# A change to a kernel

A Trainium2 kernel in Tile. Each change is traced through the code before it is run; then its result is given, and at the end why.

## The inputs

From the reference program:

~~~python
D_MODEL = 1024
BATCH = 1
SEQ = 512
DEPTH = 1
CHUNK = 64
GMLP_GROUPS = 8
GMLP_GROUP_DIM = 64
GMLP_WIDTH = GMLP_GROUPS * GMLP_GROUP_DIM
GMLP_BLOCK = 128
DIFF_HEADS = 8
DIFF_QK_DIM = 64
DIFF_V_DIM = 2 * DIFF_QK_DIM
DIFF_QK_WIDTH = DIFF_HEADS * 2 * DIFF_QK_DIM
DIFF_WIDTH = DIFF_HEADS * DIFF_V_DIM
Q_BLOCK = 128
N_GROUPS = 4
EXPERTS_PER_GROUP = 8
N_EXPERTS = N_GROUPS * EXPERTS_PER_GROUP
EXPERT_TOPK = 2
EXPERT_HIDDEN = 512
DISPATCH_BLOCK = 256
ALPHA = (2.0 * DEPTH) ** 0.25
BETA = (8.0 * DEPTH) ** -0.25
LN_EPS = 1e-5
RMS_EPS = 1e-5
OFF_U = 0
OFF_V = OFF_U + GMLP_WIDTH
OFF_Q = OFF_V + GMLP_WIDTH
OFF_K = OFF_Q + DIFF_QK_WIDTH
OFF_VAL = OFF_K + DIFF_QK_WIDTH
OFF_GA = OFF_VAL + DIFF_WIDTH
OFF_GB = OFF_GA + D_MODEL
IN_WIDTH = OFF_GB + D_MODEL
kernel_name = 'hybrid_gmlp_diffattn_hmoe_deepnorm'
~~~

The reference program's inputs, by name, type and shape:

~~~text
x: float32 [1, 512, 1024]
w_in: float32 [1, 1024, 6144]
b_in: float32 [1, 6144]
sg_ln_g: float32 [1, 512]
sg_ln_b: float32 [1, 512]
sg_w: float32 [1, 8, 128, 128]
sg_b: float32 [1, 8, 128]
w_branch_a: float32 [1, 512, 1024]
lam_q1: float32 [1, 64]
lam_k1: float32 [1, 64]
lam_q2: float32 [1, 64]
lam_k2: float32 [1, 64]
subln_g: float32 [1, 128]
w_branch_b: float32 [1, 1024, 1024]
w_out: float32 [1, 1024, 1024]
ln1_g: float32 [1, 1024]
ln1_b: float32 [1, 1024]
w_group: float32 [1, 1024, 4]
b_group: float32 [1, 4]
w_expert: float32 [1, 1024, 32]
b_expert: float32 [1, 32]
w_gate: float32 [1, 32, 1024, 512]
w_up: float32 [1, 32, 1024, 512]
w_down: float32 [1, 32, 512, 1024]
ln2_g: float32 [1, 1024]
ln2_b: float32 [1, 1024]
~~~

## The kernel

This version passes the check below. Parts that the changes do not touch are left out, as marked.

~~~python
import math
from contextlib import ExitStack
import concourse.bass as bass
import concourse.tile as tile
from concourse import mybir
from concourse.bass import ds
from concourse._compat import with_exitstack
# ... lines 8 to 13 stand in the diff
OP = mybir.AluOpType
AX = mybir.AxisListType.X
PS = bass.MemoryType.PSUM
T = 512
D = 1024
NT = 4
HEADS = 8
E = 32
FF = 512
CAP = 64
ALPHA = 2.0 ** 0.25
LAM_INIT = 0.8 - 0.6 * math.exp(-0.3 * 0)
# ... lines 26 to 31 stand in the diff
@with_exitstack
def hybrid_block(ctx: ExitStack, tc: tile.TileContext, x, w_in, b_in, sg_ln_g, sg_ln_b, sg_w, sg_b,
                 w_branch_a, lam_q1, lam_k1, lam_q2, lam_k2, subln_g, w_branch_b, w_out,
                 ln1_g, ln1_b, w_group, b_group, w_expert, b_expert, w_gate, w_up, w_down,
                 ln2_g, ln2_b, out, dbg=None):
    nc = tc.nc
    dbg = dbg or {}
    V, S, G, P = nc.vector, nc.scalar, nc.gpsimd, nc.tensor
    psum = ctx.enter_context(tc.tile_pool(name="psum", bufs=1, space=PS))
    def bank(tag):
        return psum.tile([128, 512], F32, name="ps_" + tag, tag=tag, bufs=4)
# ... lines 43 to 45 left out
    const = ctx.enter_context(tc.tile_pool(name="const", bufs=1, side="left"))
    ident = const.tile([128, 128], F32, name="ident")
    G.memset(ident, 0.0)
    G.affine_select(out=ident, in_=ident, pattern=[[-1, 128]], compare_op=OP.not_equal, fill=1.0,
                    base=0, channel_multiplier=1)
    eps_c = const.tile([128, 1], F32, name="eps_c")
    G.memset(eps_c, EPS)
    def bcast(pool, src, off, n, name, **kw):
        t = pool.tile([128, n], F32, name=name, **kw)
        G.dma_start(t, dram(src, off, [[0, 128], [1, n]]))
        return t
    RS = const.tile([128, NT, E], F32, name="RS")
    LA = const.tile([128, NT, 40], F32, name="LA")
    M8 = const.tile([128, NT, 2, 8], F32, name="M8")
    O1 = const.tile([128, NT, E], F32, name="O1")
    G.memset(LA, -BIG)
    Wm = const.tile([128, NT, E], F32, name="Wm")
    def mkpool(stack, name, side):
        return stack.enter_context(tc.tile_pool(name=name, bufs=1, side=side, reuse_waits="tile"))
    big = mkpool(ctx, "big", "right")
    def slot(tag, dtype=F32, shape=(128, 4, 512)):
# ... lines 67 to 74 stand in the diff
    g1 = ExitStack()
    gp1 = mkpool(g1, "gp1", "left")
    def split(src, hi, lo):
        S.copy(hi, src)
        V.tensor_sub(lo, src, hi.bitcast(F32))
    wcount = [0]
    def wunit(parts, nsplit=3):
        return wsplit(wload(parts), nsplit)
    def wload(parts):
        raw = big.tile([128, 2, 512], F32, name="wraw", tag="raw", bufs=2)
        c = 0
        for src, row0, ld, col0, n in parts:
            nc.sync.dma_start(raw[:, :, c:c + n], dram(src, row0 * ld + col0, [[ld, 128], [128 * ld, 2], [1, n]]))
            c += n
        return raw
    def wsplit(raw, nsplit=3):
        w = slot(f"W{wcount[0] % nsplit}", F32R, [128, 2] + list(raw.shape[1:]))
        wcount[0] += 1
        split(raw, w[:, 0], w[:, 1])
        return w[:, 0], w[:, 1]
    def mm3(o, lh, ll, rh, rl, first, last):
        P.matmul(o, lhsT=lh, rhs=rh, start=first, stop=False)
        P.matmul(o, lhsT=lh, rhs=rl, start=False, stop=False)
        P.matmul(o, lhsT=ll, rhs=rh, start=False, stop=last)
    for i in range(2):
        big.tile([128, 2, 512], F32, name="wraw", tag="raw", bufs=2)
    W_ = [slot(f"W{i}", F32R) for i in range(3)]
    X = [slot(f"X{i}", F32R) for i in range(4)]
    O = [slot(f"O{i}") for i in range(4)]
    xT = [(X[d // 2][:, 2 * (d % 2)], X[d // 2][:, 2 * (d % 2) + 1]) for d in range(8)]
    oT = []
    def load_x(d):
        t = O[d // 4][:, d % 4].rearrange("p (t c) -> p t c", t=NT)
        nc.sync.dma_start(t, dram(x, d * 128, [[D, 128], [128 * D, NT], [1, 128]]))
        return t
    def transpose_x(d, xs):
        pt = bank("w")
        for t in range(NT):
            P.transpose(pt[:, t * 128:(t + 1) * 128], xs[:, t], ident)
        split(pt, *xT[d])
# ... lines 115 to 122 left out
    qp = mkpool(att, "qp", "left")
    ap = mkpool(att, "ap", "left")
    dist = qp.tile([128, 512], F32, name="dist")
    G.iota(dist, pattern=[[-1, 512]], base=384, channel_multiplier=1, allow_small_or_imprecise_dtypes=True)
    S.activation(dist, dist, AF.Abs)
    G.memset(dist[0:64, 448:512], BIG)
    aT = [(ap.tile([128, n], F32R, name=f"aTh{g}"), ap.tile([128, n], F32R, name=f"aTl{g}"))
          for g, n in ((0, 512), (1, 384), (2, 512))]
    for i in range(2):
        G.memset(aT[2][i][:, 0:128].bitcast(F32), 0.0)
    brow = gp1.tile([49, 128], F32, name="brow")
    G.dma_start(brow[0:48, :], dram(b_in, 0, [[128, 48], [1, 128]]))
    G.dma_start(brow[48:49, :], subln_g)
    bcol = const.tile([128, 49], F32, name="bcol")
    sub8 = const.tile([128, 1], F32, name="sub8")
    def bias_columns():
        pb = bank("w")
        P.transpose(pb[:, :49], brow, ident[:49, :49])
        V.tensor_copy(bcol, pb[:, :49])
        V.tensor_scalar(sub8, bcol[:, 48:49], 1.0 - LAM_INIT, None, op0=OP.mult)
    lam = const.tile([128, 1], F32, name="lam")
    lbuf = ap.tile([128, 512], F32, name="lbuf", tag="e30")
    lq = lbuf[:, 0:256].rearrange("p (i c) -> p i c", i=4)
    for i, src in enumerate((lam_q1, lam_k1, lam_q2, lam_k2)):
        G.dma_start(lq[:, i, :], dram(src, 0, [[0, 128], [1, 64]]))
    def lambda_value():
        lscr, lsum, lexp = lbuf[:, 256:320], lbuf[:, 320:322], lbuf[:, 322:324]
        for i in range(2):
            V.scalar_tensor_tensor(lscr, lq[:, 2 * i], 1.0, lq[:, 2 * i + 1], op0=OP.mult, op1=OP.mult,
                                   accum_out=lsum[:, i:i + 1])
        S.activation(lexp, lsum, AF.Exp)
        V.tensor_scalar(lam, lexp[:, 0:1], lexp[:, 1:2], LAM_INIT, op0=OP.subtract, op1=OP.add)
    def project_qkv(u):
        heads = []
        acc = [bank("acc") for _ in range(4)]
        def prepare(k2):
# ... lines 159 to 162 left out
            raw = wload(parts)
            for i in range(2):
                transpose_x(2 * k2 + i, xs[i])
            return wsplit(raw)
        def project(k2, hi, lo):
            for c in range(4):
                for kk in range(2):
                    k = 2 * k2 + kk
                    cs = slice(c * 128, (c + 1) * 128)
                    mm3(acc[c], hi[:, kk, cs], lo[:, kk, cs], xT[k][0], xT[k][1], k == 0, k == 7)
        with ExitStack() as order:
            if u == 0:
                order.enter_context(tc.manual_schedule())
# ... lines 176 to 182 left out
        for j in range(2):
# ... lines 184 to 190 left out
            for ps, bi, hi, lo in ((acc[j], 8 + h, qh, ql), (acc[2 + j], 16 + h, kh, kl)):
                b = bcol[:, bi:bi + 1]
                S.activation(hi, ps, AF.Identity, bias=b)
                V.scalar_tensor_tensor(lo, ps, b, hi.bitcast(F32), op0=OP.add, op1=OP.subtract)
# ... lines 195 to 205 left out
        raw = [bank("acc" if u else "w") for _ in range(2)]
        for k4 in range(2):
            rw = big.tile([128, 4, 256], F32, name="wraw", tag="raw", bufs=2)
            nc.sync.dma_start(rw, dram(w_in, k4 * 512 * 6144 + OFF_VAL + u * 256, [[6144, 128], [128 * 6144, 4], [1, 256]]))
            hi, lo = wsplit(rw)
            for t in range(NT):
                ts = slice(t * 128, (t + 1) * 128)
                o = raw[t // 2][:, (t % 2) * 256:(t % 2) * 256 + 256]
                for kk in range(4):
# ... lines 215 to 225 left out
    def attend(h, QS, K1, kl, vh, vl):
# ... lines 227 to 231 left out
        at = []
# ... lines 233 to 254 left out
        tiles = []
        for g, n in ((0, 512), (1, 384), (2, 384)):
            pt = bank("w")
# ... lines 258 to 276 left out
        S.copy(o32, po)
        return o32
    def mean_squares(o32):
        pm = bank("w")
        for r in range(2):
            sq = [ap.tile([128, T], F32, name="sq", tag=tag) for tag in ("e30", "e31", "bias", "sq")]
            for c in range(4):
                S.activation(sq[c], o32[4 * r + c], AF.Square)
            for c in range(4):
                P.matmul(pm[32 * c:32 * c + 32, :], lhsT=strip[:, r], rhs=sq[c], start=r == 0, stop=r == 1,
                         skip_group_check=True)
        return pm
    def sublayer_norm(o32, pm):
# ... lines 290 to 294 left out
        G.iota(hw[:, 0].rearrange("p (r c) n -> p r c n", r=2), pattern=[[1, 2], [32, 4], [0, 128]], base=0,
               channel_multiplier=-1, allow_small_or_imprecise_dtypes=True)
        V.tensor_scalar(hw[:, 1], hw[:, 0], -16.0, None, op0=OP.is_equal)
        V.scalar_tensor_tensor(hsel, hw[:, 0], 0.0, hw[:, 1], op0=OP.is_equal, op1=OP.add)
# ... lines 299 to 303 left out
        S.activation(rinv[:, 0], pm, AF.Sqrt, bias=eps_c)
        V.reciprocal(rinv[:, 0], rinv[:, 0])
        S.copy(rms, rinv[:, 0])
        S.activation(rinv[:, 1], rms.bitcast(F32), AF.Copy, scale=low[:, 0:1])
        V.scalar_tensor_tensor(rms, rinv[:, 0], low[:, 1:2], rinv[:, 1], op0=OP.mult, op1=OP.add)
        on = []
        for h in range(HEADS):
            pb = bank("w")
            P.matmul(pb, lhsT=hsel[:, h], rhs=rms, start=True, stop=True)
            on.append(gp.tile([128, T], F32, name="on", bufs=2))
            V.scalar_tensor_tensor(on[h], o32[h], sub8, pb, op0=OP.mult, op1=OP.mult)
            if h % 2:
                O[h // 2] = slot(f"O{h // 2}", F32R)
# ... lines 317 to 326 left out
    for part, dst in ((1, vv), (0, uu)):
        if part == 0:
            pm = mean_squares(o32)
        acc = [bank("acc") for _ in range(NT)]
        buv = bcast(gp1, b_in, part * 512, 512, "buv")
        for k2 in range(4):
            hi, lo = wunit([(w_in, k2 * 256, 6144, part * 512, 512)])
            for t in range(NT):
                ts = slice(t * 128, (t + 1) * 128)
                for kk in range(2):
                    k = 2 * k2 + kk
                    mm3(acc[t], xT[k][0][:, ts], xT[k][1][:, ts], hi[:, kk], lo[:, kk], k == 0, k == 7)
        for t in range(NT):
            V.tensor_tensor(dst[:, t], acc[t], buv, op=OP.add)
            S.activation(dst[:, t], dst[:, t], AF.Gelu)
    att.close()
    late = mkpool(ctx, "late", "right")
    Z = [slot(f"Z{i}", F32R) for i in range(2)]
    zT = [(Z[f // 2][:, 2 * (f % 2)], Z[f // 2][:, 2 * (f % 2) + 1]) for f in range(4)]
    slot("E0")
    gm = ExitStack()
    gp = mkpool(gm, "gp", "left")
# ... lines 349 to 353 left out
    sgg = bcast(gp, sg_ln_g, 0, 512, "sgg")
    sgb = bcast(gp, sg_ln_b, 0, 512, "sgb")
    bsr = gp.tile([8, 128], F32, name="bsr")
    G.dma_start(bsr, sg_b[0])
    pb = bank("w")
    P.transpose(pb[:, :8], bsr, ident[:8, :8])
# ... lines 360 to 365 left out
    for g in range(2):
        pt = bank("w")
        for i in range(4):
            P.transpose(pt[:, i * 128:(i + 1) * 128], wsr[:, 4 * g + i, :], ident)
        th = gp.tile([128, 4, 128], F32R, name=f"wsh{g}")
        tl = gp.tile([128, 4, 128], F32R, name=f"wsl{g}")
        split(pt.rearrange("p (a b) -> p a b", a=4), th, tl)
# ... lines 373 to 375 left out
    def norm_stats(pool, src, nchunk, name):
        st = pool.tile([128, nchunk, 6], F32, name=name + "st", bufs=2)
        for i in range(nchunk):
            V.bn_stats(st[:, i], src[:, i * 512:(i + 1) * 512])
        return norm_finish(pool, st, name)
    def norm_finish(pool, st, name):
        mv = pool.tile([128, 2], F32, name=name + "mv", bufs=2)
        V.bn_aggr(mv, st)
        rstd = pool.tile([128, 1], F32, name=name + "rstd", bufs=2)
        S.activation(rstd, mv[:, 1:2], AF.Sqrt, bias=eps_c)
        V.reciprocal(rstd, rstd)
        return mv[:, 0:1], rstd
    for t in range(NT):
        mean, rstd = norm_stats(gp, vv[:, t], 1, "sg")
        V.scalar_tensor_tensor(vv[:, t], vv[:, t], mean, sgg, op0=OP.subtract, op1=OP.mult)
        V.scalar_tensor_tensor(vv[:, t], vv[:, t], rstd, sgb, op0=OP.mult, op1=OP.add)
        split(vv[:, t], vvh[:, t], vvl[:, t])
    for g in range(8):
        pm = bank("w")
        gs = slice(g * 64, (g + 1) * 64)
        po = pm[:, :256].rearrange("p (n c) -> p n c", n=4)
        mm3(po, wsT[g // 4][0][:, g % 4], wsT[g // 4][1][:, g % 4], vvh[:, :, gs], vvl[:, :, gs], True, True)
        V.scalar_tensor_tensor(vv[:, :, gs], po, bs[:, g:g + 1], uu[:, :, gs], op0=OP.add, op1=OP.mult)
    for f in range(4):
        pt = bank("w")
        for t in range(NT):
            P.transpose(pt[:, t * 128:(t + 1) * 128], vv[:, t, f * 128:(f + 1) * 128], ident)
        split(pt, *zT[f])
# ... lines 404 to 406 left out
            nc.sync.dma_start(dbg["zTl"][f], zT[f][1].bitcast(F32))
    gm.close()
    g1.close()
    late2 = mkpool(ctx, "late2", "right")
    hp = mkpool(ctx, "hp", "left")
    h = [hp.tile([128, D], F32, name=f"h{t}") for t in range(NT)]
    sTp = mkpool(ctx, "sTp", "left")
# ... lines 414 to 424 stand in the diff
        if r < 8:
            return dram((w_gate, w_up)[r // 4], (2 * p * D + 256 * (r % 4) + 128 * kk) * FF,
# ... lines 427 to 440 stand in the diff
        if stream[0] is not None:
            if 9 <= stream[0] < 19:
                load_chunks(stream[0] - 7, stream[0] - 6)
            stream[0] += 1
        return raw
    def fm_product(src, ld, col0, kt, rhs, tag):
        acc = [bank(tag) for _ in range(4)]
        for k2 in range(kt // 2):
            hi, lo = wsplit(load_unit([(src, k2 * 256, ld, col0, 512)]))
            for c in range(4):
                cs = slice(c * 128, (c + 1) * 128)
                for kk in range(2):
                    k = 2 * k2 + kk
                    mm3(acc[c], hi[:, kk, cs], lo[:, kk, cs], rhs[k][0], rhs[k][1], k == 0, k == kt - 1)
        return acc
    desc = const.tile([128, 32], F32, name="desc")
    G.iota(desc, pattern=[[-1, 32]], base=32, channel_multiplier=0, allow_small_or_imprecise_dtypes=True)
    eid = const.tile([128, E], F32, name="eid")
    G.iota(eid, pattern=[[1, E]], base=0, channel_multiplier=0, allow_small_or_imprecise_dtypes=True)
    grp = const.tile([128, E], F32, name="grp")
    G.iota(grp.rearrange("p (g e) -> p g e", g=4), pattern=[[1, 4], [0, 8]], base=0, channel_multiplier=0,
           allow_small_or_imprecise_dtypes=True)
    io1 = const.tile([128, CAP], F32, name="io1")
    G.iota(io1, pattern=[[1, CAP]], base=1, channel_multiplier=0, allow_small_or_imprecise_dtypes=True)
    ones_b = const.tile([128, 128], BF, name="ones_b")
    G.memset(ones_b, 1.0)
    tri = const.tile([128, 128], BF, name="tri")
# ... lines 468 to 476 stand in the diff
           allow_small_or_imprecise_dtypes=True)
    wr = rq.tile([128, 8, 100], F32, name="wr")
    G.memset(wr, 0.0)
    G.dma_start(wr[:, :, 32:36], dram(w_group, 0, [[4, 128], [512, 8], [1, 4]]))
    G.dma_start(wr[:, :, 0:32], dram(w_expert, 0, [[32, 128], [128 * 32, 8], [1, 32]]))
    tmp = rp.tile([128, 2, T], F32, name="tmp", tag="t2")[:, 0]
    gbr, ones_f, br = tmp[0:16, 0:128], tmp[:, 128:256], tmp[:, 256:292]
    G.dma_start(gbr[0:8], dram(ln1_g, 0, [[128, 8], [1, 128]]))
    G.dma_start(gbr[8:16], dram(ln1_b, 0, [[128, 8], [1, 128]]))
# ... lines 486 to 498 stand in the diff
            P.matmul(psc[:, :100], lhsT=ones_f, rhs=wr[:, d], start=d == 0, stop=d == 7)
        V.tensor_copy(rs_, psc[:, 0:36])
        V.tensor_add(rc_, psc[:, 64:100], br)
    for n in range(2):
        if n == 1:
            stream[0] = 0
            load_chunks(0, 2)
            for t in range(NT):
                nc.sync.dma_start(h[t], x[0, t * 128:(t + 1) * 128, :])
        part = [rp.tile([128, 2, T], F32, name=f"part{c}", tag=f"t{c}") for c in range(2)]
        pc = [part[c // 2][:, c % 2] for c in range(4)]
        gate = fm_product(w_in, 6144, OFF_GB + n * 512, 8, xT, "acc")
        for c in range(4):
            S.activation(pc[c], gate[c], AF.Sigmoid, bias=bcol[:, 40 + 4 * n + c:41 + 4 * n + c])
        prod = fm_product(w_branch_b, 1024, n * 512, 8, oT, "w")
        for c in range(4):
            V.tensor_mul(pc[c], pc[c], prod[c])
        if n == 0:
            fold_router()
        prod = fm_product(w_branch_a, 1024, n * 512, 4, zT, "acc")
        gate = fm_product(w_in, 6144, OFF_GA + n * 512, 8, xT, "w")
        sgt = rp.tile([128, 2, T], F32, name="sg", tag="t2")
        for c in range(4):
            sg = sgt[:, c % 2]
            S.activation(sg, gate[c], AF.Sigmoid, bias=bcol[:, 32 + 4 * n + c:33 + 4 * n + c])
            V.tensor_mul(sg, sg, prod[c])
            V.tensor_add(pc[c], pc[c], sg)
# ... lines 526 to 535 stand in the diff
        if v < 8:
            raws[v] = load_unit([(w_out, (v % 4) * 256, 1024, (v // 4) * 512, 512)])
    def w_out_split(v):
        if v < 8:
            if v >= 5:
                ring.append(f"W{wcount[0] % 3}")
            units[v] = wsplit(raws.pop(v))
    def out_proj(acc, v, t):
        hi, lo = units[v]
        ts = slice(t * 128, (t + 1) * 128)
        for kk in range(2):
            k = 2 * (v % 4) + kk
            mm3(acc[t], sT[k][0][:, ts], sT[k][1][:, ts], hi[:, kk], lo[:, kk], k == 0, k == 7)
    def residual(acc, n, t):
        hn = h[t][:, n * 512:(n + 1) * 512]
        V.scalar_tensor_tensor(hn, hn, ALPHA, acc[t], op0=OP.mult, op1=OP.add)
    def stats(n, t):
        V.bn_stats(st1[t][:, n], h[t][:, n * 512:(n + 1) * 512])
    def transposes(n, t):
        pt = bank("acc")
        for i in range(4):
            P.transpose(pt[:, i * 128:(i + 1) * 128], h[t][:, n * 512 + i * 128:n * 512 + (i + 1) * 128], ident)
        if t % 2 == 0:
            hTs[n, t // 2] = rp.tile([128, 2, 4, 128], F32, name="hT", tag=f"t{2 if n else t // 2}")
        hT = hTs[n, t // 2][:, t % 2]
        S.copy(hT, pt.rearrange("p (a b) -> p a b", a=4))
        return hT
    def norm_scalars(pool, st, name):
        mv = pool.tile([128, 2], F32, name=name + "mv", bufs=2)
        V.bn_aggr(mv, st)
        rstd = pool.tile([128, 1], F32, name=name + "rstd", bufs=2)
        S.activation(rstd, mv[:, 1:2], AF.Sqrt, bias=eps_c)
        V.reciprocal(rstd, rstd)
        nb = pool.tile([128, 1], F32, name=name + "nb", bufs=2)
        V.tensor_scalar(nb, mv[:, 0:1], rstd, -1.0, op0=OP.mult, op1=OP.mult)
        return rstd, nb
    def logits_mm(t, hT1):
# ... lines 573 to 579 stand in the diff
        V.scalar_tensor_tensor(L[:, :36], pl[:, :36], rstd, u, op0=OP.mult, op1=OP.add)
        if "L" in dbg:
            nc.sync.dma_start(dbg["L"][t], L[:, :36])
        i8 = rq.tile([128, 2, 8], U32, name="i8", bufs=2)
        M = rq.tile([128, E], F32, name="M", bufs=2)
        V.max(out=m8[:, 0], in_=L[:, 32:40])
        V.max_index(out=i8[:, 0], in_max=m8[:, 0], in_values=L[:, 32:40])
        V.tensor_scalar(M, grp, i8[:, 0, 0:1], -BIG, op0=OP.not_equal, op1=OP.mult)
        V.tensor_add(M, M, L[:, 0:32])
        V.max(out=m8[:, 1], in_=M)
        V.max_index(out=i8[:, 1], in_max=m8[:, 1], in_values=M)
        V.tensor_scalar(o1, eid, i8[:, 1, 0:1], None, op0=OP.is_equal)
        V.scalar_tensor_tensor(sel[:, t], eid, i8[:, 1, 1:2], o1, op0=OP.is_equal, op1=OP.add)
    def rank_mm(t):
        pr = bank("acc")
        for s in range(t):
            P.matmul(pr[:, :E], lhsT=ones_b, rhs=sel[:, s], start=s == 0, stop=False)
        P.matmul(pr[:, :E], lhsT=tri, rhs=sel[:, t], start=t == 0, stop=True)
        return pr
    def rank(t, pr):
# ... lines 600 to 610 stand in the diff
                V.tensor_scalar(xe[:, d], src, g, b, op0=OP.mult, op1=OP.add)
        return xe
    def gather0_mm(pg, t):
        for d in range(8):
            P.matmul(pg[d // 4][:, (d % 4) * 128:(d % 4 + 1) * 128], lhsT=h[t][:, d * 128:(d + 1) * 128],
                     rhs=oh0[:, t], start=d % 4 == 0 and t == 0, stop=t == NT - 1,
                     skip_group_check=True)
    def gate_exps():
        gx = const.tile([128, NT, 8], F32, name="gx")
        V.tensor_tensor(gx[:, :, 0:4], LA[:, :, 32:36], M8[:, :, 0, 0:1].to_broadcast([128, NT, 4]), op=OP.subtract)
        V.tensor_sub(gx[:, :, 4:5], M8[:, :, 1, 1:2], M8[:, :, 1, 0:1])
        S.activation(gx[:, :, 0:5], gx[:, :, 0:5], AF.Exp)
        S.activation(warm, eps_c, AF.Silu)
        return gx
    def gate_weights(gx):
        gs, w1, w2 = [const.tile([128, NT], F32, name=n) for n in ("gs", "w1", "w2")]
        V.tensor_reduce(gs, gx[:, :, 0:4], axis=AX, op=OP.add)
        ex = gx[:, :, 4]
        V.scalar_tensor_tensor(w1, ex, 1.0, gs, op0=OP.add, op1=OP.mult)
        V.reciprocal(w1, w1)
        V.tensor_mul(w2, w1, ex)
        wb = const.tile([128, NT, E], F32, name="wb")
        V.tensor_sub(wb, sel, O1)
        V.tensor_mul(wb, wb, w2[:, :, None].to_broadcast([128, NT, E]))
        V.tensor_mul(O1, O1, w1[:, :, None].to_broadcast([128, NT, E]))
        V.tensor_add(Wm, O1, wb)
# ... lines 637 to 644 stand in the diff
        rstd, nb = norm_scalars(rq, st1[t], "l1")
        u = rq.tile([128, 36], F32, name="u", bufs=2)
        V.scalar_tensor_tensor(u, rs_, nb, rc_, op0=OP.mult, op1=OP.add)
        S.activation(h[t], h[t], AF.Identity, bias=nb, scale=rstd)
        return rstd, u
    for v in range(2):
        w_out_load(v)
# ... lines 652 to 655 left out
    with tc.manual_schedule():
        S.activation(warm, eps_c, AF.Sqrt)
        acc0 = [bank("acc") for _ in range(NT)]
# ... lines 659 to 663 left out
        acc1 = [bank("w") for _ in range(NT)]
# ... lines 665 to 673 left out
        load_chunks(12, 15)
        ready, hT1, pl = {}, {}, {}
# ... lines 676 to 680 left out
        for t in range(NT):
# ... lines 682 to 685 left out
            if t >= 1:
                pl[t - 1] = logits_mm(t - 1, hT1[t - 1])
            residual(acc1, 1, t)
            stats(1, t)
            if t >= 1:
                if t == 2:
                    oh0 = rp.tile([128, 2, NT, CAP * 2], F32, name="oh0", tag="t0")[:, 0]
                if t >= 2:
                    rank_of(t - 2)
                choose(t - 1, pl[t - 1], *ready[t - 1])
        load_chunks(15, 17)
        t = NT - 1
        pg = [bank("w"), bank("w")]
        half1(t)
        gather0_mm(pg, 0)
        pl[t] = logits_mm(t, hT1[t])
        rank_of(t - 1)
        choose(t, pl[t], *ready[t])
        gx = gate_exps()
        gather0_mm(pg, 1)
# ... lines 706 to 757 stand in the diff
        for t in range(NT):
            P.matmul(pi[:, :8], lhsT=ohf[:, t], rhs=aux[:, t, p], start=t == 0, stop=t == NT - 1)
        tid = mw.tile([128, 1], F32, name="tid", bufs=2)
        ws = mw.tile([128, 1], F32, name="ws", bufs=2)
        V.tensor_reduce(tid, pi[:, 0:2], axis=AX, op=OP.add)
        V.tensor_reduce(ws[0:64], pi[0:64, 2:5], axis=AX, op=OP.add)
        V.tensor_reduce(ws[64:128], pi[64:128, 5:8], axis=AX, op=OP.add)
        return tid, ws
    def token_hot(tid):
# ... lines 767 to 792 stand in the diff
        if po is None:
            po = bank("acc")
        for k in ks:
            for j in range(2):
                P.matmul(po[j * 64:(j + 1) * 64, :], lhsT=hT[:, k, j * 64:(j + 1) * 64],
                         rhs=chunk(p, 8 + 2 * n, j, k), start=k == 0, stop=k == 3,
                         skip_group_check=True)
        if ks[-1] != 3:
            return po
        oh = mw.tile([128, 512], F32R, name="ohi", tag="ohi", bufs=2)
        ol = mw.tile([128, 512], F32R, name="olo", tag="olo", bufs=2)
        S.activation(oh, po, AF.Copy, scale=ws)
# ... lines 805 to 815 stand in the diff
        mx = nc.values_load(cnti[0:1, E:E + 1], min_val=0, max_val=T)
        with tc.If(mx > CAP):
            wov = mw.tile([128, NT, E], F32, name="wov")
            V.scalar_tensor_tensor(wov, RS, float(CAP), Wm, op0=OP.is_gt, op1=OP.mult)
            ecur = mw.tile([128, 1], F32, name="ecur")
            V.memset(ecur, float(E + 1))
            with tc.For_i(0, E, 1) as e:
                V.tensor_scalar(ecur, ecur, -1.0, None, op0=OP.add)
                ce = nc.values_load(cnti[0:1, ds(e, 1)], min_val=0, max_val=T)
                with tc.If(ce > CAP):
                    for t in range(NT):
                        wc = mw.tile([128, 1], F32, name="wc")
                        scr = mw.tile([128, E], F32, name="oscr")
                        V.scalar_tensor_tensor(scr, desc, ecur, wov[:, t], op0=OP.is_equal, op1=OP.mult, accum_out=wc)
                        hx = [mw.tile([128, 4, 128], F32, name="hx", tag="olo", bufs=2) for _ in range(2)]
                        for d2 in range(2):
# ... lines 832 to 844 stand in the diff
                                for c in range(2):
                                    cs = slice(c * 256, (c + 1) * 256)
                                    w = mw.tile([128, 1, 256], F32, name="ow")
                                    nc.sync.dma_start(w, src[0][ds(e, 1), k * 128:(k + 1) * 128, cs]
# ... lines 849 to 855 stand in the diff
                                for c in range(2):
                                    cs = slice(n * 512 + c * 256, n * 512 + (c + 1) * 256)
                                    w = mw.tile([128, 1, 256], F32, name="ow")
                                    nc.sync.dma_start(w, w_down[0][ds(e, 1), k * 128:(k + 1) * 128, cs]
                                                      .rearrange("o p f -> p o f"))
                                    P.matmul(po[:, c * 256:(c + 1) * 256], lhsT=aT[:, k], rhs=w[:, 0],
                                             start=k == 0 and c == 0, stop=k == 3, skip_group_check=True)
                            yn = y[t][:, n * 512:(n + 1) * 512]
                            V.scalar_tensor_tensor(yn, po, wc, yn, op0=OP.mult, op1=OP.add)
    st2 = [mw.tile([128, 2, 6], F32, name=f"st2{t}") for t in range(NT)]
    cnti = const.tile([1, E + 1], I32, name="cnti")
    def counts():
        pn = bank("w")
        for t in range(NT):
            P.matmul(pn[:32, :E], lhsT=ones_b[:, :32], rhs=sel[:, t], start=t == 0, stop=t == NT - 1)
        V.tensor_copy(cnti[:, :E], pn[0:1, :E])
        V.tensor_reduce(cnti[:, E:E + 1], pn[0:1, :E], axis=AX, op=OP.max)
    warm2 = mw.tile([128, 1], F32, name="warm2")
    def ln2_params():
        l2 = slot(ring[12 * (E // 2) % len(ring)])
        for i, src in enumerate((ln2_g, ln2_b)):
            nc.sync.dma_start(l2[:, 2 * i:2 * i + 2], dram(src, 0, [[0, 128], [512, 2], [1, 512]]))
        return l2
    def y_banks():
        pc = [bank("w") for _ in range(NT)]
        for t in range(NT):
            P.matmul(pc[t], lhsT=ident, rhs=y[t][:, 512:], start=True, stop=False, skip_group_check=True)
        return pc
    last = {}
    def finish(l2, pc, ohT, oh, ol):
        for t in range(NT):
            ts = slice(t * 128, (t + 1) * 128)
            P.matmul(pc[t], lhsT=ohT[:, ts], rhs=oh, start=False, stop=False, skip_group_check=True)
            P.matmul(pc[t], lhsT=ohT[:, ts], rhs=ol, start=False, stop=True, skip_group_check=True)
        mv2 = mw.tile([128, NT, 2], F32, name="mv2")
        sc = mw.tile([128, NT, 2], F32, name="sc")
        def deviation(t):
            V.bn_stats(st2[t][:, 1], pc[t])
            V.bn_aggr(mv2[:, t], st2[t])
            S.activation(sc[:, t, 0:1], mv2[:, t, 1:2], AF.Sqrt, bias=eps_c)
        def scalars(t):
            V.reciprocal(sc[:, t, 0:1], sc[:, t, 0:1])
            V.tensor_scalar(sc[:, t, 1:2], mv2[:, t, 0:1], sc[:, t, 0:1], -1.0, op0=OP.mult, op1=OP.mult)
        def normalise(t, n):
            cs = slice(n * 512, (n + 1) * 512)
            S.activation(y[t][:, cs], pc[t] if n else y[t][:, cs], AF.Identity, bias=sc[:, t, 1:2], scale=sc[:, t, 0:1])
        def affine(eng, t, n):
            cs = slice(n * 512, (n + 1) * 512)
            eng.tensor_mul(y[t][:, cs], y[t][:, cs], l2[:, n])
            eng.tensor_add(y[t][:, cs], y[t][:, cs], l2[:, 2 + n])
            nc.sync.dma_start(out[0, t * 128:(t + 1) * 128, cs], y[t][:, cs])
# ... lines 907 to 917 left out
    def pair(p, gu, ohf, nxt):
        tid, ws = slot_info(p, ohf)
        sl = glu(*gu)
        pg, xe = None, None
        if p + 1 < E // 2:
            pg = [bank("acc"), bank("acc")]
            gather_mm(pg, nxt, 0, 2)
        else:
            S.activation(warm2, eps_c, AF.Sqrt)
        hT = glu_transpose(sl, "w" if p < E // 2 - 1 else "acc")
        if p:
            ohT = token_hot(tid)
        if pg:
            gather_mm(pg, nxt, 2, 4)
        o0 = down(p, 0, hT, ws)
        if pg:
            gather_mm(pg, nxt, 4, 6)
        if p == E // 2 - 1:
            last["l2"] = ln2_params()
            po = down(p, 1, hT, ws, None, (0, 1))
            combine(p, 0, ohT, *o0, tag="acc")
            for t in range(NT):
                V.bn_stats(st2[t][:, 0], y[t][:, 0:512])
            finish(last["l2"], last["pc"], ohT, *down(p, 1, hT, ws, po, (2, 3)))
            return None, None, None, None
        if p:
            combine(p, 0, ohT, *o0)
        o1 = down(p, 1, hT, ws)
        load_chunks(12 * p + 8 + AHEAD, 12 * (p + 1) + AHEAD)
        if pg:
            gather_mm(pg, nxt, 6, 8)
            xe = evacuate(pg)
        if not p:
            ohT = token_hot(tid)
            combine(p, 0, ohT, *o0)
        combine(p, 1, ohT, *o1)
        if p == 0:
            counts()
        nx2 = one_hot(p + 2) if p + 2 < E // 2 else None
        if p == E // 2 - 2:
            last["pc"] = y_banks()
        if pg and p != OVERFLOW_AFTER:
# ... lines 960 to 970 stand in the diff
                scale_h(G, t, n)
        scale_h(V, NT - 1, 1)
        tok1 = mv.tile([128, T], F32, name="tok1", tag="tok1")
        G.iota(tok1, pattern=[[1, T]], base=1, channel_multiplier=0, allow_small_or_imprecise_dtypes=True)
        for p in range(OVERFLOW_AFTER + 1):
            gu, ohf, nxt, xe = pair(p, gu, ohf, nxt)
    if "RS" in dbg:
# ... lines 978 to 980 left out
    with tc.manual_schedule():
        gu = gate_up(OVERFLOW_AFTER + 1, xe)
        for p in range(OVERFLOW_AFTER + 1, E // 2):
            gu, ohf, nxt, xe = pair(p, gu, ohf, nxt)
_INS = ['x', 'w_in', 'b_in', 'sg_ln_g', 'sg_ln_b', 'sg_w', 'sg_b', 'w_branch_a', 'lam_q1', 'lam_k1', 'lam_q2',
        'lam_k2', 'subln_g', 'w_branch_b', 'w_out', 'ln1_g', 'ln1_b', 'w_group', 'b_group', 'w_expert', 'b_expert',
        'w_gate', 'w_up', 'w_down', 'ln2_g', 'ln2_b']
_OUTS = [((1, 512, 1024), 'float32')]
def kernel(**inputs):
# ... lines 990 to 996 stand in the diff
        arrays[f"in_{name}_dram"] = a
        args.append(nc.dram_tensor(f"in_{name}_dram", a.shape, mybir.dt.from_np(a.dtype), kind="ExternalInput").ap())
    for i, (shape, dtype) in enumerate(_OUTS):
        dt = mybir.dt.from_np(_np.dtype(dtype))
        args.append(nc.dram_tensor(f"out_{i}_dram", shape, dt, kind="ExternalOutput").ap())
    with tile.TileContext(nc) as tc:
        hybrid_block(tc, *args)
# ... lines 1004 to 1006 left out
~~~

## The check

Each version is built for the chip and then run in the instruction-level simulator with its race detector on. The run must end, and the outputs must be finite and agree with the reference within bounds. A version can fail by a data race, a semaphore race, a deadlock, NaN or inf, wrong values, a read of memory that it has not written, or a refusal by the build. The simulator fills memory that was never written with NaN and refuses most reads of bytes that still belong to an earlier tile. Tile gives a tile its slot at its first write; tiles of one tag take their slots in the order in which the code first writes them, while other ready work may be reordered; a deadlock over slots is found when the kernel is built.

## Change 1, to the kernel above

~~~diff
--- before.py
+++ after.py
@@ -8,6 +8,7 @@
 F32 = mybir.dt.float32
 F32R = mybir.dt.float32r
 BF = mybir.dt.bfloat16
+F16 = mybir.dt.float16
 I32 = mybir.dt.int32
 U32 = mybir.dt.uint32
 AF = mybir.ActivationFunctionType
@@ -26,6 +27,8 @@
 EPS = 1e-5
 BIG = 1e30
 OVERFLOW_AFTER = 12
+HSCALE, WSCALE = 2.0 ** 10, 2.0 ** 14
+SCRATCH = 2048
 OFF_Q, OFF_K, OFF_VAL, OFF_GA, OFF_GB = 1024, 2048, 3072, 4096, 5120
 def dram(ap, offset, dims):
     return bass.AP(tensor=ap.tensor, offset=ap.offset + offset, ap=dims)
@@ -67,8 +70,10 @@
         pool = big
         if tag in ("Z0", "Z1", "E0"):
             pool = late
-        elif tag == "E1":
+        elif tag in ("E1", "E2"):
             pool = late2
+        elif tag == "E3":
+            pool = late3
         elif tag[0] == "S":
             pool = sTp
         return pool.tile(list(shape), dtype, name="s" + tag, tag=tag)
@@ -414,11 +419,12 @@
     S_ = [slot(f"S{i}", F32R) for i in range(4)]
     sT = [(S_[f // 2][:, 2 * (f % 2)], S_[f // 2][:, 2 * (f % 2) + 1]) for f in range(8)]
     slot("E1")
+    slot("E2")
     mv = mkpool(ctx, "mv", "left")
     p4 = ExitStack()
     rp = mkpool(p4, "rp", "left")
     rq = mkpool(p4, "rq", "left")
-    ring = ["E0", "E1", "O0", "O1", "O2", "O3", "Z0", "Z1", "X0", "X1", "X2", "X3", "S0", "S1"]
+    ring = ["E0", "E1", "E2", "O0", "O1", "O2", "O3", "Z0", "Z1", "X0", "X1", "X2", "X3", "S0", "S1"]
     chunks = {}
     def chunk_src(i, kk):
         p, r = divmod(i, 12)
@@ -427,14 +433,19 @@
                         [[FF, 128], [D * FF, 2], [1, FF]])
         return dram(w_down, (2 * p * FF + 256 * (r % 2) + 128 * kk) * D + 512 * ((r - 8) // 2),
                     [[D, 128], [FF * D, 2], [1, 512]])
+    def halves(tag):
+        if tag == "raw":
+            return [big.tile([128, 2, 512], F32, name="craw", tag="raw", bufs=2) for _ in range(2)]
+        c = slot(tag, F32, (128, 2, 2, 512))
+        return [c[:, kk] for kk in range(2)]
     def load_chunks(i0, i1):
         for i in range(i0, min(i1, 12 * (E // 2))):
             if i not in chunks:
-                chunks[i] = slot(ring[i % len(ring)], F32, (128, 2, 2, 512))
+                chunks[i] = halves(ring[i % len(ring)])
                 for kk in range(2):
-                    nc.sync.dma_start(chunks[i][:, kk], chunk_src(i, kk))
+                    nc.sync.dma_start(chunks[i][kk], chunk_src(i, kk))
     def chunk(p, r, j, k):
-        return chunks[12 * p + r + k // 2][:, k % 2, j]
+        return chunks[12 * p + r + k // 2][k % 2][:, j]
     stream = [None]
     def load_unit(parts):
         raw = wload(parts)
@@ -468,9 +479,9 @@
     G.affine_select(out=tri, in_=ones_b, pattern=[[1, 128]], compare_op=OP.is_gt, fill=0.0, base=0,
                     channel_multiplier=-1)
     sel = const.tile([128, NT, E], BF, name="sel")
-    identb = const.tile([128, 128], BF, name="identb")
+    identb = const.tile([128, 128], F16, name="identb")
     V.tensor_copy(identb, ident)
-    aux = const.tile([128, NT, E // 2, 8], BF, name="aux")
+    aux = const.tile([128, NT, E // 2, 8], F16, name="aux")
     for t in range(NT):
         G.memset(aux[:, t, :, 1], float(128 * t))
     G.iota(aux[:, :, :, 0], pattern=[[0, NT], [0, E // 2]], base=1, channel_multiplier=1,
@@ -486,13 +497,15 @@
     G.dma_start(br[:, 32:36], dram(b_group, 0, [[0, 128], [1, 4]]))
     G.dma_start(br[:, 0:32], dram(b_expert, 0, [[0, 128], [1, 32]]))
     rs_, rc_ = rq.tile([128, 36], F32, name="rs"), rq.tile([128, 36], F32, name="rc")
-    gbc = const.tile([128, 16], F32, name="gbc")
+    gbc = const.tile([128, 3, 8], F32, name="gbc")
     def fold_router():
         pgb = bank("acc")
         P.transpose(pgb[:, :16], gbr, ident[:16, :16])
-        V.tensor_copy(gbc, pgb[:, :16])
-        V.tensor_tensor(wr[:, :, 64:100], wr[:, :, 0:36], gbc[:, 8:16, None].to_broadcast([128, 8, 36]), op=OP.mult)
-        V.tensor_tensor(wr[:, :, 0:36], wr[:, :, 0:36], gbc[:, 0:8, None].to_broadcast([128, 8, 36]), op=OP.mult)
+        V.tensor_copy(gbc[:, 0], pgb[:, 0:8])
+        V.tensor_scalar(gbc[:, 1], gbc[:, 0], 1.0 / HSCALE, None, op0=OP.mult)
+        V.tensor_copy(gbc[:, 2], pgb[:, 8:16])
+        V.tensor_tensor(wr[:, :, 64:100], wr[:, :, 0:36], gbc[:, 2, :, None].to_broadcast([128, 8, 36]), op=OP.mult)
+        V.tensor_tensor(wr[:, :, 0:36], wr[:, :, 0:36], gbc[:, 0, :, None].to_broadcast([128, 8, 36]), op=OP.mult)
         G.memset(ones_f, 1.0)
         psc = bank("acc")
         for d in range(8):
@@ -526,10 +539,13 @@
             split(pc[c], *sT[4 * n + c])
     st1 = [rq.tile([128, 2, 6], F32, name=f"st1{t}") for t in range(NT)]
     warm = rq.tile([128, 1], F32, name="warm")
-    lg = [bcast(mv, ln1_g, n * 512, 512, f"lg{n}", tag=("sl", "ohT")[n]) for n in range(2)]
-    lb = [bcast(mv, ln1_b, n * 512, 512, f"lb{n}", tag=("hT", "tok1")[n]) for n in range(2)]
-    for v in lg + lb:
-        G.tensor_scalar(v, v, ALPHA, None, op0=OP.mult)
+    lgb0 = mv.tile([128, 2, 512], F32, name="lgb0", tag="xh")
+    lg = [lgb0[:, 0], mv.tile([128, 512], F32, name="lg1", tag="ohT")]
+    lb = [lgb0[:, 1], mv.tile([128, 512], F32, name="lb1", tag="tok1")]
+    for n in range(2):
+        for v, src in ((lg[n], ln1_g), (lb[n], ln1_b)):
+            G.dma_start(v, dram(src, n * 512, [[0, 128], [1, 512]]))
+            G.tensor_scalar(v, v, ALPHA, None, op0=OP.mult)
     hT0, hTs = {}, {}
     raws, units = {}, {}
     def w_out_load(v):
@@ -573,7 +589,7 @@
         pl = bank("acc")
         for d in range(8):
             src = hT0[t] if d < 4 else hT1
-            P.matmul(pl[:, :100], lhsT=src[:, d % 4], rhs=wr[:, d], start=d == 0, stop=d == 7)
+            P.matmul(pl[:, :36], lhsT=src[:, d % 4], rhs=wr[:, d, 0:36], start=d == 0, stop=d == 7)
         return pl
     def choose(t, pl, rstd, u):
         L, m8, o1 = LA[:, t], M8[:, t], O1[:, t]
@@ -600,11 +616,12 @@
         V.scalar_tensor_tensor(RS[:, t], pr[:, :E], 1.0, sel[:, t], op0=OP.add, op1=OP.mult)
         V.tensor_tensor(oh0[:, t].rearrange("p (e s) -> p e s", e=2), io1[:, None, :].to_broadcast([128, 2, CAP]),
                         RS[:, t, 0:2, None].to_broadcast([128, 2, CAP]), op=OP.is_equal)
-    def evacuate(pg):
-        xe = big.tile([128, 8, 128], F32, name="xe", tag="raw", bufs=2)
+    def evacuate(pg, first=False):
+        pool, tag = (rp, "t1") if first else (mv, "xh")
+        xe = pool.tile([128, 8, 128], F32, name="xe", tag=tag)
         for d in range(8):
             src = pg[d // 4][:, (d % 4) * 128:(d % 4 + 1) * 128]
-            g, b = gbc[:, d:d + 1], gbc[:, 8 + d:9 + d]
+            g, b = gbc[:, 0 if first else 1, d:d + 1], gbc[:, 2, d:d + 1]
             if d < 4:
                 S.activation(xe[:, d], src, AF.Identity, bias=b, scale=g)
             else:
@@ -637,8 +654,8 @@
         flat = lambda v: v.rearrange("p t e -> p (t e)")
         ax = aux.rearrange("p t q j -> p (t q) j")[:, :, 2:8].rearrange("p q (e j) -> p q e j", j=3)
         wv, rv = [flat(v).rearrange("p (q e) -> p q e", e=2) for v in (Wm, wb)]
-        V.tensor_copy(ax[:, :, :, 0], wv)
-        V.tensor_sub(rv, wv, ax[:, :, :, 0])
+        V.tensor_scalar(ax[:, :, :, 0], wv, WSCALE, None, op0=OP.mult)
+        V.scalar_tensor_tensor(rv, wv, WSCALE, ax[:, :, :, 0], op0=OP.mult, op1=OP.subtract)
         V.tensor_copy(ax[:, :, :, 1], rv)
         V.tensor_sub(ax[:, :, :, 2], rv, ax[:, :, :, 1])
     def norm1(t):
@@ -706,52 +723,53 @@
         gather0_mm(pg, 2)
         rank_of(t)
         gather0_mm(pg, 3)
-        xe = evacuate(pg)
+        xe = evacuate(pg, True)
+    def gate_up(p, xe):
+        pg, pu = bank("acc"), bank("acc")
+        for o, base in ((pg, 0), (pu, 4)):
+            for k in range(8):
+                for j in range(2):
+                    P.matmul(o[j * 64:(j + 1) * 64, :], lhsT=xe[:, k, j * 64:(j + 1) * 64],
+                             rhs=chunk(p, base, j, k), start=k == 0, stop=k == 7,
+                             skip_group_check=True)
+        if p:
+            load_chunks(12 * p + AHEAD, 12 * p + 8 + AHEAD)
+        return pg, pu
+    with tc.manual_schedule():
+        gu = gate_up(0, xe)
+    ring += ["raw", "E3"]
     AHEAD = len(ring)
     p4.close()
+    late3 = mkpool(ctx, "late3", "right")
+    slot("E3")
     mw = mkpool(ctx, "mw", "left")
-    hs = []
-    for i in range(4):
-        if i < 2:
-            g = sTp.tile([128, 4, D], BF, name=f"hs{i}", tag=f"S{2 + i}")
-        elif i == 2:
-            g = big.tile([128, 2, D], BF, name="hs2", tag="raw", bufs=2)
-        else:
-            g = mw.tile([128, 2, D], BF, name="hs3")
-        hs += [g[:, j] for j in range(4 if i < 2 else 2)]
-    hs = [hs[3 * t:3 * t + 3] for t in range(NT)]
+    HS = [sTp.tile([128, 4, D], F16, name=f"hs{i}", tag=f"S{2 + i}") for i in range(2)]
+    hs = {}
     y = h
     for tag in ("ohi", "olo"):
         for i in range(2):
             mw.tile([128, 512], F32, name=tag, tag=tag, bufs=2)
     for i in range(2):
-        mw.tile([128, NT, 2, CAP], BF, name="oh", tag="oh", bufs=2)
-    def split_h(t0):
-        halves = [(t, slice(n * 512, (n + 1) * 512)) for t in (t0, t0 + 1) for n in range(2)]
-        r1 = [mw.tile([128, 512], F32, name="r1", tag=("ohi", "olo")[i // 2], bufs=2) for i in range(4)]
-        for t, cs in halves:
-            S.copy(hs[t][0][:, cs], h[t][:, cs])
-        for i, (t, cs) in enumerate(halves):
-            V.tensor_sub(r1[i], h[t][:, cs], hs[t][0][:, cs])
-        for i, (t, cs) in enumerate(halves):
-            S.copy(hs[t][1][:, cs], r1[i])
-        for i, (t, cs) in enumerate(halves):
-            V.tensor_sub(hs[t][2][:, cs], r1[i], hs[t][1][:, cs])
+        mw.tile([128, NT, 2, CAP], F16, name="oh", tag="oh", bufs=2)
+    def split_h(t):
+        hs[t] = [HS[t // 2][:, 2 * (t % 2) + j] for j in range(2)]
+        S.activation(hs[t][0], h[t], AF.Copy, scale=HSCALE)
+        V.scalar_tensor_tensor(hs[t][1], h[t], HSCALE, hs[t][0], op0=OP.mult, op1=OP.subtract)
     def scale_h(eng, t, n):
         cs = slice(n * 512, (n + 1) * 512)
         eng.tensor_mul(y[t][:, cs], h[t][:, cs], lg[n])
         eng.tensor_add(y[t][:, cs], y[t][:, cs], lb[n])
     def one_hot(p):
-        oh = mw.tile([128, NT, 2, CAP], BF, name="oh", tag="oh", bufs=2)
+        oh = mw.tile([128, NT, 2, CAP], F16, name="oh", tag="oh", bufs=2)
         V.tensor_tensor(oh, io1[:, None, None, :].to_broadcast([128, NT, 2, CAP]),
                         RS[:, :, 2 * p:2 * p + 2, None].to_broadcast([128, NT, 2, CAP]), op=OP.is_equal)
         return oh.rearrange("p t e s -> p t (e s)")
     def gather_mm(pg, ohf, d0, d1):
         for d in range(d0, d1):
             for t in range(NT):
-                for j in range(3):
+                for j in range(2):
                     P.matmul(pg[d // 4][:, (d % 4) * 128:(d % 4 + 1) * 128], lhsT=hs[t][j][:, d * 128:(d + 1) * 128],
-                             rhs=ohf[:, t], start=d % 4 == 0 and t == 0 and j == 0, stop=t == NT - 1 and j == 2,
+                             rhs=ohf[:, t], start=d % 4 == 0 and t == 0 and j == 0, stop=t == NT - 1 and j == 1,
                              skip_group_check=True)
     def slot_info(p, ohf):
         pi = bank("w" if p < E // 2 - 1 else "acc")
@@ -767,26 +785,16 @@
         ohT = mv.tile([128, T], F32R, name="ohT", tag="ohT")
         V.tensor_scalar(ohT, tok1, tid, None, op0=OP.is_equal)
         return ohT
-    def gate_up(p, xe):
-        pg, pu = bank("acc"), bank("acc")
-        for o, base in ((pg, 0), (pu, 4)):
-            for k in range(8):
-                for j in range(2):
-                    P.matmul(o[j * 64:(j + 1) * 64, :], lhsT=xe[:, k, j * 64:(j + 1) * 64],
-                             rhs=chunk(p, base, j, k), start=k == 0, stop=k == 7,
-                             skip_group_check=True)
-        load_chunks(12 * p + AHEAD, 12 * p + 8 + AHEAD)
-        return pg, pu
-    def glu(pg, pu):
-        sl = mv.tile([128, FF], F32, name="sl", tag="sl")
-        S.activation(sl, pg, AF.Silu)
-        V.tensor_mul(sl, sl, pu)
-        return sl
-    def glu_transpose(sl, tag="w"):
+    def glu(pg, pu, scale=1.0 / WSCALE):
+        sh = mv.tile([128, 2, FF], F32, name="sh", tag="xh")
+        S.activation(sh[:, 0], pg, AF.Silu)
+        V.scalar_tensor_tensor(sh[:, 0], sh[:, 0], scale, pu, op0=OP.mult, op1=OP.mult)
+        return sh
+    def glu_transpose(sh, tag="w"):
         pt = bank(tag)
         for f in range(4):
-            P.transpose(pt[:, f * 128:(f + 1) * 128], sl[:, f * 128:(f + 1) * 128], ident)
-        hT = mv.tile([128, 4, 128], F32, name="hT", tag="hT")
+            P.transpose(pt[:, f * 128:(f + 1) * 128], sh[:, 0, f * 128:(f + 1) * 128], ident)
+        hT = sh[:, 1].rearrange("p (a b) -> p a b", a=4)
         S.copy(hT, pt.rearrange("p (a b) -> p a b", a=4))
         return hT
     def down(p, n, hT, ws, po=None, ks=range(4)):
@@ -805,11 +813,12 @@
         V.scalar_tensor_tensor(ol, po, ws, oh.bitcast(F32), op0=OP.mult, op1=OP.subtract)
         return oh, ol
     def combine(p, n, ohT, oh, ol, tag="w"):
-        for t in range(NT):
-            pc = bank(tag)
-            ts = slice(t * 128, (t + 1) * 128)
-            P.matmul(pc, lhsT=ohT[:, ts], rhs=oh, start=True, stop=False)
-            P.matmul(pc, lhsT=ohT[:, ts], rhs=ol, start=False, stop=True)
+        pcs = [bank(tag) for _ in range(NT)]
+        for i, o in enumerate((oh, ol)):
+            for t in range(NT):
+                P.matmul(pcs[t], lhsT=ohT[:, t * 128:(t + 1) * 128], rhs=o, start=i == 0, stop=i == 1)
+        for t in range(NT):
+            pc = pcs[t]
             yn = y[t][:, n * 512:(n + 1) * 512]
             V.tensor_add(yn, yn, pc)
     def overflow():
@@ -832,13 +841,13 @@
                             pt = bank("w")
                             for i in range(4):
                                 d = 4 * d2 + i
-                                for j in range(3):
+                                for j in range(2):
                                     P.matmul(pt[:, i * 128:(i + 1) * 128], lhsT=hs[t][j][:, d * 128:(d + 1) * 128],
-                                             rhs=identb, start=i == 0 and j == 0, stop=j == 2, skip_group_check=True)
+                                             rhs=identb, start=i == 0 and j == 0, stop=j == 1, skip_group_check=True)
                             for i in range(4):
                                 d = 4 * d2 + i
-                                V.tensor_scalar(hx[d2][:, i], pt[:, i * 128:(i + 1) * 128], gbc[:, d:d + 1],
-                                                gbc[:, 8 + d:9 + d], op0=OP.mult, op1=OP.add)
+                                V.tensor_scalar(hx[d2][:, i], pt[:, i * 128:(i + 1) * 128], gbc[:, 1, d:d + 1],
+                                                gbc[:, 2, d:d + 1], op0=OP.mult, op1=OP.add)
                         pgu = [bank("acc"), bank("acc")]
                         for k in range(8):
                             for src, o in ((w_gate, pgu[0]), (w_up, pgu[1])):
@@ -849,7 +858,7 @@
                                                       .rearrange("o p f -> p o f"))
                                     P.matmul(o[:, cs], lhsT=hx[k // 4][:, k % 4], rhs=w[:, 0],
                                              start=k == 0 and c == 0, stop=k == 7, skip_group_check=True)
-                        aT = glu_transpose(glu(*pgu))
+                        aT = glu_transpose(glu(*pgu, 1.0))
                         for n in range(2):
                             po = bank("acc")
                             for k in range(4):
@@ -960,11 +969,11 @@
             gu = gate_up(p + 1, xe)
         return gu, nxt, nx2, xe
     with tc.manual_schedule():
-        gu = gate_up(0, xe)
+        load_chunks(0, AHEAD + 8)
         gate_weights(gx)
         ohf = one_hot(0)
-        split_h(0)
-        split_h(2)
+        for t in range(NT):
+            split_h(t)
         nxt = one_hot(1)
         for n in range(2):
             for t in range(NT - n):
@@ -990,7 +999,7 @@
     import numpy as _np
     import concourse.bacc as _bacc
     from concourse.bass_utils import run_bass_kernel_spmd as _run
-    nc = _bacc.Bacc("TRN2", target_bir_lowering=False, num_devices=1)
+    nc = _bacc.Bacc("TRN2", target_bir_lowering=False, num_devices=1, dynamic_dma_scratch_size=SCRATCH)
     arrays, args = {}, []
     for name in _INS:
         a = _np.ascontiguousarray(inputs[name])
~~~

### Trace

1. The diff, hunk by hunk.
 - Constants: adds `F16`, `HSCALE` 2^10, `WSCALE` 2^14 and `SCRATCH` 2048.
 - Slots: "E2" joins `late2`; "E3" goes to a new `late3`.
 - Ring and chunks: `ring` gains "E2" (15 entries). `halves` returns two halves, from tag "raw" if that is the entry. `chunk` indexes a list.
 - `identb` and `aux` become F16. `gbc` becomes [128,3,8].
 - `lg`/`lb`: `lgb0` moves to tag "xh" of `mv`; `lg1` and `lb1` use "ohT" and "tok1".
 - `logits_mm` narrows from 100 to 36 columns. `evacuate` writes `rp` "t1" first and `mv` "xh" afterwards.
 - `Wm` in `aux` is scaled. `gate_up(0)` moves before `p4.close()`. Ring gains "raw" and "E3". `hs` becomes two F16 parts.
 - `glu` and `glu_transpose` share one "xh" tile. `combine` uses four banks. `overflow` adapts. A bulk load replaces the first refill. The DMA scratch size is passed to `Bacc`.

2. Scales. Does 2^10 on `h` or 2^14 on the weights overflow fp16? `h` is normalised, so a value near 6 gives about 6144, and w1 = 1/((1+ex)·gs) with gs ≥ 1 gives at most 16384; both stay below 65504. Pairs after the first gather `HSCALE`·h, and `gbc[:, 1]` holds the gain divided by `HSCALE`. Pair 0 gathers `h` itself through `gather0_mm` and uses `gbc[:, 0]`. `ws` carries 2^14 and `glu` multiplies by `1.0 / WSCALE`. In `overflow`, `wc` comes from unscaled `Wm`, and `glu(*pgu, 1.0)` matches it. Token numbers up to 384+128 split into two fp16-exact addends. The arithmetic closes.

3. `gbc` and logits. `fold_router` writes rows 0, 1 and 2 before `evacuate` reads them. `choose` reads `pl[:, :36]`, exactly the columns now written. Columns 64:100 of `wr` still feed `psc`. Nothing unwritten is read here.

4. Ring indices. Three W tags are appended for v = 5, 6, 7, so the length is 18 in the first phase: chunk 2 = E2, 3..6 = O, 7, 8 = Z, 9..12 = X, 13, 14 = S0, S1, 15, 16 = W. `stream` at 9 loads chunk 2 into fresh E2; O0 is loaded at 10, after the four `w_branch_b` units 4..7. Z0 comes at 14, after units 8 and 9; X0 at 16, after units 10..13. Every reused slot is taken no earlier than its readers were issued.

5. After "raw" and "E3" the length is 20. Do chunks 0..17 keep their slots? Yes, since both moduli exceed 17. `load_chunks(0, AHEAD + 8)` covers 0..27: 17 = last W, 18 = raw, 19 = E3, 20..27 reuse entries 0..7, whose readers in `gate_up(0, xe)` were already traced. Pair 0 then loads 28..31 after `down`. At the end 192 % 20 = 12, X3, previously holding chunk 172, which is pair 14, r = 4; it has been read. Python's `AHEAD` is unbound while `gate_up(0, ...)` runs, but `if p:` skips its use.

6. Halves. A `halves("raw")` tile is [128,2,512], and `[:, j]` gives [128,512], the same as a half of the eight-KiB slot. The DMA pattern is 128 × 2 × 512, so shapes agree.

7. Space. Right side at the end: big 8+24+32+32 = 96 KiB, late 24, late2 16, late3 8, so 147456 bytes. Printed left side: hp 16384, sTp 32768, mv 8192, mw's main tags 10240 plus about 2200 of small tiles; const is about 7000. The sum is about 224240. With 224 KiB = 229376 less the 2048 scratch, 227328 is available. The total stays about 3 KiB under, without being exact. The Trainium skill gives a 16 KiB carveout as usual and does not say what a 2 KiB one refuses.

8. `combine` asks for four banks of a tag with `bufs=4`. Each earlier "w" bank (`pi`, the transpose `pt`) has its reader earlier in the code, and the final two pairs use "acc" where `pc` holds the four "w" banks. In pair 15, `combine(p, 0, ..., tag="acc")` runs while `po` of `down(p, 1, ..., (0, 1))` is still accumulating in "acc": do four banks fit beside it? The first three fit, and the fourth needs `po`'s slot under rotation by free slots. In the old loop each `pc` was freed by its `tensor_add` before the next was needed. In the new one all four are written by the first `i` pass before any `tensor_add`, and `po` is read only by the later `down(p, 1, hT, ws, po, (2, 3))`. So four live banks plus `po` make five on four slots. The fourth `pcs` cannot get a bank until `po` is released, and `po`'s last matmuls come after `combine` in a `manual_schedule` block. This is a cycle.

9. Tag "xh", `bufs=1`. Within a pair: `glu` writes `sh`, `down(p, 1, ...)` last reads `sh[:, 1]`, then `evacuate` writes `xe`, `gate_up(p + 1, xe)` reads it, and the next `glu` follows. One slot suffices on that path. `lgb0` is released by `scale_h` with n = 0 before pair 0's `sh`.

10. What of pair 12? `if pg and p != OVERFLOW_AFTER:` skips `gate_up(13)`, yet `xe = evacuate(pg)` has filled "xh". Its reader is `gate_up(OVERFLOW_AFTER + 1, xe)` in the last block. `overflow` calls `glu(*pgu, 1.0)`, which wants another "xh" tile. The call to `overflow` stands in left-out lines; if it lies between the two blocks, `sh` waits for a reader that comes after it. Formerly `xe` lay in "raw" and `sl` had its own tag. This second cycle rests on the unseen call position.

11. DMA and engine legality. `split_h` writes SBUF fp16 from ScalarE and VectorE, `G.dma_start` of `lgb0` halves has no cast, and matmul pairs are fp16 with fp16. `split_h` reads `h` before `scale_h` overwrites it, in traced order.

12. Weighing. Scales, chunk indices and shapes hold. Step 8 shows five banks needed from four on printed lines in pair 15, and step 10 a single-slot tag held across the overflow path. Both are slot cycles, found when the kernel is scheduled, before any value is computed. The forecast is a deadlock over slots at build; the less certain space total is the main alternative.

Verdict before the run: it deadlocks (chance of passing: 5 in 100).

### Result

The version deadlocked.

~~~text
DeadlockException: Deadlock detected!
Tile sh_7432 (needed by I-7270, BassTileConditionalBlock from kernel.py::826) is waiting for a slot of tag 'xh' of pool 'mv' (bufs=1); all of that tag's slots are held by xe_7228.
Tile sW0_8099 (needed by I-8100, InstDMACopy from kernel.py::446) is waiting for a slot of tag 'W0' of pool 'big' (bufs=1); all of that tag's slots are held by sW0_6848.
If the tiles on a line above must be live at the same time, raise bufs= for their tag or give some of them another tag.
  line 1011, in kernel: with tile.TileContext(nc) as tc:
~~~

## Trying a fix

Step 10: `sh_7432` of `overflow` waits for `xh`, `bufs=1`, held by `xe_7228` of pair 12. `sW0_8099` behind `sW0_6848` is likely its consequence. `overflow` needs slots free there: tag `ohi`, without new space. Step 8's five banks on four in pair 15 are mended too.

~~~diff
--- before.py
+++ after.py
@@ -786,14 +786,18 @@
         V.tensor_scalar(ohT, tok1, tid, None, op0=OP.is_equal)
         return ohT
-    def glu(pg, pu, scale=1.0 / WSCALE):
-        sh = mv.tile([128, 2, FF], F32, name="sh", tag="xh")
-        S.activation(sh[:, 0], pg, AF.Silu)
-        V.scalar_tensor_tensor(sh[:, 0], sh[:, 0], scale, pu, op0=OP.mult, op1=OP.mult)
+    def glu(pg, pu, scale=1.0 / WSCALE, spare=False):
+        if spare:
+            sh = [mw.tile([128, FF], F32, name="sho", tag="ohi", bufs=2) for _ in range(2)]
+        else:
+            both = mv.tile([128, 2, FF], F32, name="sh", tag="xh")
+            sh = [both[:, 0], both[:, 1]]
+        S.activation(sh[0], pg, AF.Silu)
+        V.scalar_tensor_tensor(sh[0], sh[0], scale, pu, op0=OP.mult, op1=OP.mult)
         return sh
     def glu_transpose(sh, tag="w"):
         pt = bank(tag)
         for f in range(4):
-            P.transpose(pt[:, f * 128:(f + 1) * 128], sh[:, 0, f * 128:(f + 1) * 128], ident)
-        hT = sh[:, 1].rearrange("p (a b) -> p a b", a=4)
+            P.transpose(pt[:, f * 128:(f + 1) * 128], sh[0][:, f * 128:(f + 1) * 128], ident)
+        hT = sh[1].rearrange("p (a b) -> p a b", a=4)
         S.copy(hT, pt.rearrange("p (a b) -> p a b", a=4))
         return hT
@@ -859,5 +863,5 @@
                                     P.matmul(o[:, cs], lhsT=hx[k // 4][:, k % 4], rhs=w[:, 0],
                                              start=k == 0 and c == 0, stop=k == 7, skip_group_check=True)
-                        aT = glu_transpose(glu(*pgu, 1.0))
+                        aT = glu_transpose(glu(*pgu, 1.0, True))
                         for n in range(2):
                             po = bank("acc")
@@ -944,6 +948,6 @@
         if p == E // 2 - 1:
             last["l2"] = ln2_params()
+            combine(p, 0, ohT, *o0, tag="acc")
             po = down(p, 1, hT, ws, None, (0, 1))
-            combine(p, 0, ohT, *o0, tag="acc")
             for t in range(NT):
                 V.bn_stats(st2[t][:, 0], y[t][:, 0:512])
~~~

In `overflow` the two halves take the two `ohi` slots, last read by pair 12's `combine`, so `xe` may stay in `xh`. In pair 15 the four `acc` banks are drained before `po` is written. No pool grows. The risks are the narrow space total of step 7, a fault that the deadlock hid in the fp16 or ring changes, and slot order inside the conditional block. Chance of passing: 77 in 100.

The patched version passed the check.

The run confirms that the patched version builds and passes; it was not run on a chip. The patch cures the slot cycle of `xh` and adds no space. Swapping `combine` and `down` changes the order of pair 15, and no run tested that hunk alone. That four `acc` banks are "drained before `po` is written" is more than the code asks: `po` needs one freed slot. Where `overflow` is called was a guess at left-out lines.

## Why change 1 failed

A tile in a single-slot tag may not wait for a reader that has to come after a block that needs the same slot. Here `if pg and p != OVERFLOW_AFTER:` leaves `xe` to the last `manual_schedule` block, while `glu_transpose(glu(*pgu, 1.0))` in `overflow` asks for the tag. Before the change `xe` lay in "raw", and `sl` and `hT` had tags of their own.

In `combine` the old loop drained each bank before it needed another, which left room for an open `po`.

On a chip. The build stops while the instructions are being ordered, so no program exists and nothing reaches a chip.

The trace in hindsight. The forecast was right, and step 10 reached the reported cause. It rested on the left-out position of the call, with which the message and the passing run agree.

Step 8, `combine` with five "acc" banks wanted from four, is not named by the message. The patched version removes it by placing `combine(p, 0, ohT, *o0, tag="acc")` before `po = down(p, 1, hT, ws, None, (0, 1))`. That it alone would deadlock was not run.

False, step 8: "the final two pairs use "acc"". `bank("w" if p < E // 2 - 1 else "acc")` and `glu_transpose(sl, "w" if p < E // 2 - 1 else "acc")`, which the change leaves as they are, turn to "acc" only for pair 15; pair 14 still uses "w", and `y_banks` takes the four "w" banks near its end. Step 7's sum is partly estimated and settles nothing.

To carry over. When a change moves tiles into a tag that others use, list every path that asks for the tag, conditional blocks included, and count the tiles of it that still await a reader that has to come after that path: the tag needs at least enough slots for these and for the tiles that the path itself keeps live. With one slot, none may still be waiting for such a reader.
